# A change to a kernel

A Trainium2 kernel in Tile for eight cores. Each change is traced through the code before it is run; then its result is given, and at the end why.

## The inputs

From the reference program:

~~~python
D_MODEL = 1024
BATCH = 1
SEQ = 256
DEPTH = 2
HEAD_DIM = 64
A_GROUPS = 4
A_CHUNK = 128
A_GROUP_DIM = 128
A_WIDTH = A_GROUPS * A_GROUP_DIM
B_PATTERNS = ((128, 1), (512, 4), (2048, 16))
B_GROUPS = len(B_PATTERNS)
B_HEADS_PER_GROUP = 4
B_WIDTH = B_GROUPS * B_HEADS_PER_GROUP * HEAD_DIM
B_OUT = B_HEADS_PER_GROUP * HEAD_DIM
B_QBLOCK = 128
C_HEADS = 8
C_WIDTH = C_HEADS * HEAD_DIM
C_QBLOCK = 128
N_BRANCH = 3
SPLIT_A = 2 * A_WIDTH
SPLIT_B = SPLIT_A + 3 * B_WIDTH
SPLIT_C = SPLIT_B + 3 * C_WIDTH
IN_COLS = SPLIT_C + N_BRANCH * D_MODEL
D_FF = 2816
EPS = 1e-6
kernel_name = "hybrid_gated_gmlp_dilated_stickbreaking_block"
_first_inputs = setup_float32
_narrow_inputs = setup_float32
~~~

## The kernel

This version passes the check below. Parts that the changes do not touch are left out, as marked.

~~~python
from concourse import mybir, bass
BF = mybir.dt.bfloat16
F32 = mybir.dt.float32
I32 = mybir.dt.int32
ALU = mybir.AluOpType
ACT = mybir.ActivationFunctionType
AX = mybir.AxisListType
EPS = 1e-6
NEG = -1e30
SA, SB, SC = 1024, 3328, 4864
M8 = ("core_a", "core_b", "hbm")
def input_shard_spec():
    spec = {}
    for g in ("ffn1_post_g", "mix_pre_g", "mix_post_g", "ffn2_pre_g", "ffn2_post_g",
              "a_ln_g", "a_ln_b"):
        spec[g] = (None, M8)
    for w in ("ffn1_wo", "ffn2_wo", "w_pa", "w_pb", "w_pc", "w_o"):
        spec[w] = (None, None, M8)
    spec["a_ws"] = (None, ("core_a", "core_b"), None, None)
    spec["a_bs"] = (None, ("core_a", "core_b"), None)
    return spec
def kernel(tc, ins, outs):
    nc = tc.nc
    out = outs[0]
    pid = nc.partition_id()
    with tc.sbuf_pool(name="sb", bufs=1) as pool, tc.sbuf_pool(name="wk", bufs=2) as wk, \
            tc.psum_pool(name="ps", bufs=1) as pp:
        Body(tc, nc, ins, out, pid, pool, wk, pp).run()
class Body:
    def __init__(s, tc, nc, ins, out, pid, pool, wk, pp):
        s.tc, s.nc, s.ins, s.out, s.pid, s.pool, s.wk, s.pp = tc, nc, ins, out, pid, pool, wk, pp
        s.n, s.bi, s.kept, s.live = 0, 5, {}, []
        s.chunks = []
        s.gs2 = s.T([1, 4], F32, 'gs2')
        s.gsb = s.T([1, 8], BF, 'gsb')
    def T(s, shape, dt, name):
        return s.pool.tile(shape, dt, name=name)
    def W(s, shape, dt, tag):
        s.n += 1
        return s.wk.tile(shape, dt, name=f"{tag}_{s.n}", tag=tag, bufs=2 if tag in ("gs", "th", "pp", "aa", "xt", "xg", "xn", "V2", "Rc", "q", "gg") else 1)
    def bank(s, dt=F32, keep=False):
        s.n += 1
        while True:
            s.bi = (s.bi + 1) % 6
            if s.bi not in s.kept.values():
                break
        b = s.pp.tile([128, 512 if dt == F32 else 1024], dt, name=f"bk_{s.n}", tag=f"bk{s.bi}", bufs=1)
        if keep:
            s.kept[id(b)] = s.bi
            s.live.append(b)
        return b
    def free(s, *banks):
        for b in banks:
            del s.kept[id(b)]
    def sc(s, dt=F32):
        s.n += 1
        return s.pp.tile([128, 1024 if dt == F32 else 2048], dt, name=f"sc_{s.n}", tag="sc", bufs=1)
    def load_ffn(s, l, f):
        s.stage = 3 * l + f - (f == 1)
        nc, pid = s.nc, s.pid
        wi, wo = s.ins[f"ffn{f}_wi"], s.ins[f"ffn{f}_wo"]
        g = s.pool.tile([128, 8, 352], BF, name=f"wg{f}{l}", tag="wg", bufs=3)
        u = s.pool.tile([128, 8, 352], BF, name=f"wu{f}{l}", tag="wu", bufs=3)
        o = s.pool.tile([128, 8, 3, 128], BF, name=f"wo{f}{l}", tag="wo", bufs=3)
        def wic(dst, h, off):
            ks = slice(2 * h, 2 * h + 2)
            s.add(0.55, lambda: nc.sync.dma_start(out=dst[:, ks], in_=wi[l, 256 * h:256 * h + 256, bass.ds(pid * 352 + off, 352)].rearrange("(k p) c -> p k c", p=128)))
# ... lines 68 to 71 left out
        def woc(h):
            s.add(0.78, lambda: nc.sync.dma_start(out=o[:, 4 * h:4 * h + 4, 0:2], in_=wv[4 * h:4 * h + 4, 0:256].rearrange("r (p j) c -> p r (j c)", j=2)))
        def woe(h):
            s.add(0.55, lambda: nc.sync.dma_start(out=o[0:96, 4 * h:4 * h + 4, 2], in_=wv[4 * h:4 * h + 4, 256:352].rearrange("r p c -> p r c")))
# ... lines 76 to 81 left out
    def load_mix(s, l):
        s.stage = 3 * l + 1
        nc, pid, ins = s.nc, s.pid, s.ins
        w = s.pool.tile([128, 8, 1280], BF, name=f"win{l}", tag="win", bufs=1)
        src = ins["w_in"]
        def col(dst, base, n):
            s.add(0.73, lambda: nc.sync.dma_start(out=w[:, :, dst:dst + n], in_=src[l, :, bass.ds(base, n)].rearrange("(k p) c -> p k c", p=128)))
        def colh(dst, base, n, h):
            s.add(0.73, lambda: nc.sync.dma_start(out=w[:, 4 * h:4 * h + 4, dst:dst + n], in_=src[l, 512 * h:512 * h + 512, bass.ds(base, n)].rearrange("(k p) c -> p k c", p=128)))
        hd = (pid // 2) * 64
# ... lines 92 to 115 left out
        wo = s.T([128, 8, 128], BF, f"wom{l}")
# ... lines 117 to 119 left out
        return w, wac, wb, wo
    def add(s, cost, fn):
        s.chunks.append((s.stage, cost, fn))
    def need(s, stage):
        while s.chunks and s.chunks[0][0] <= stage + .01:
            s.chunks.pop(0)[2]()
    def pump(s, us, gate=None, hops=1):
        if not s.chunks or us <= 0:
            return
        if gate is not None:
            d = s.gs2[0:1, 0:1] if gate.dtype == F32 else s.gsb[0:1, 0:1]
            s.nc.sync.dma_start(out=d, in_=gate)
            if hops > 1:
                s.nc.sync.dma_start(out=s.gs2[0:1, 2:3] if gate.dtype == F32 else s.gsb[0:1, 4:5], in_=d)
        while s.chunks and us >= s.chunks[0][1] / 2:
            us -= s.chunks[0][1]
            s.chunks.pop(0)[2]()
    GN = ("ffn1_pre_g", "mix_pre_g", "ffn2_pre_g", "ffn1_post_g", "mix_post_g", "ffn2_post_g")
    def setup(s):
        nc, ins = s.nc, s.ins
# ... lines 140 to 142 left out
        for t in range(2):
            nc.sync.dma_start(out=s.xs[:, t], in_=ins["x"][0, 128 * t:128 * t + 128, :])
        nc.scalar.dma_start(out=g8[:], in_=ins["ffn1_pre_g"][0, :].rearrange("(k p) -> k p", k=8))
        s.pump(4.4)
        s.gr = s.T([1, 6, 2, 128], BF, "gr")
        nc.sync.dma_start(out=s.gr[:, 0], in_=ins[s.GN[0]][:, bass.ds(s.pid * 128, 128)].rearrange("(o l) c -> o l c", o=1))
        for i in range(1, 6):
            nc.sync.dma_start(out=s.gr[:, i], in_=ins[s.GN[i]][:, :].rearrange("(o l) c -> o l c", o=1))
        s.gl = s.T([1, 2, 64], BF, "gl")
        nc.sync.dma_start(out=s.gl[:], in_=ins["a_ln_g"][:, :].rearrange("(o l) c -> o l c", o=1))
        s.ws = s.T([128, 2, 128], BF, "ws")
        nc.sync.dma_start(out=s.ws[:], in_=ins["a_ws"][:, 0].rearrange("l t q -> t l q"))
        s.wb2 = s.T([2, 2, 128], BF, "wb2")
        nc.sync.dma_start(out=s.wb2[1:2], in_=ins["a_bs"][:, 0].rearrange("(o l) c -> o l c", o=1))
        s.zb = s.T([128, 512], BF, "zb")
        nc.vector.memset(s.zb[:], 0.0)
        s.lb2 = s.T([2, 2, 64], BF, "lb2")
        nc.vector.memset(s.lb2[:], 1.0)
        nc.sync.dma_start(out=s.lb2[0:1], in_=ins["a_ln_b"][:, :].rearrange("(o l) c -> o l c", o=1))
        s.pump(4.1)
        s.onesf = s.T([128, 128], F32, "onesf")
# ... lines 164 to 170 left out
        s.mh = s.T([128, 2], F32, "mh")
        nc.vector.memset(s.mh[:], -0.5)
        s.idb = s.T([128, 128], BF, "idb")
        nc.vector.tensor_copy(s.idb[:], s.idf[:])
        b = s.bank()
        for _ in range(5):
# ... lines 177 to 192 left out
        s.pre, s.post, s.pn = (s.T([128, 6, 128], F32, n) for n in ("pre", "post", "pn"))
        s.g8 = g8
    def gain_rows(s, g):
# ... lines 196 to 198 left out
        for l in range(2):
# ... lines 200 to 202 left out
            else:
                nc.scalar.copy(dst, b[:, 128 * l:128 * l + 128])
    def setup2a(s):
        nc = s.nc
        s.bm = s.T([128, 3, 256], BF, "bmx")
        vp = nc.vector.partition_id()
        s.x = s.T([128, 2, 128], F32, "x0")
        nc.vector.tensor_copy(s.x[:], s.xs[:, :, bass.ds(vp * 128, 128)])
        s.qb = vp % 2
        s.qoff = s.qb * 128
        for i, g in enumerate((0, 2, 1)):
            nc.vector.tensor_copy(s.bm[:, i], s.bc[:, g, bass.ds(128 - s.qoff, 256)])
        s.wm = s.T([128, 2, 128], BF, "wm")
        for l in range(2):
            nc.gpsimd.affine_select(out=s.wm[:, l], in_=s.ws[:, l], pattern=[[-1, 128]], compare_op=ALU.is_ge, fill=0.0, base=0, channel_multiplier=1)
    def setup2b(s, step):
        nc = s.nc
        if step == 0:
            for g in (3, 1):
                s.gain_rows(g)
            s.wT = s.T([128, 2, 128], BF, "wT")
            b = s.bank(BF)
            for l in range(2):
                nc.tensor.transpose(b[:, 128 * l:128 * l + 128], s.wm[:, l], s.idb[:])
            nc.vector.tensor_copy(s.wT[:], b[:, 0:256])
            for i in (0, 3):
                nc.gpsimd.tensor_tensor(out=s.pn[:, i], in0=s.post[:, i], in1=s.pre[:, i + 1], op=ALU.mult)
        elif step == 1:
            for g in (4, 2):
                s.gain_rows(g)
            b = s.bank()
            nc.tensor.matmul(b[0:1, 0:256], lhsT=s.onesb[:, 0:1], rhs=s.wT[:], start=True, stop=True)
            nc.scalar.copy(s.wb2[0:1], b[0:1, 0:256])
            for i in (1, 4):
                nc.gpsimd.tensor_tensor(out=s.pn[:, i], in0=s.post[:, i], in1=s.pre[:, i + 1], op=ALU.mult)
        else:
            for g in (0, 5):
                s.gain_rows(g)
            s.ga, s.ab = s.T([128, 2, 64], F32, "ga"), s.T([128, 2, 64], F32, "ab")
            b = s.bank()
            nc.tensor.matmul(b[:, 0:128], lhsT=s.onesb[0:1, :], rhs=s.gl[0:1].rearrange("o l c -> o (l c)"), start=True, stop=True)
            nc.scalar.mul(s.ga[:], b[:, 0:128], 0.5)
            b = s.bank()
            for l in range(2):
                nc.tensor.matmul(b[:, 64 * l:64 * l + 64], lhsT=s.wb2[:, l], rhs=s.lb2[:, l], start=True, stop=True)
            nc.scalar.mul(s.ab[:], b[:, 0:128], 0.5)
            nc.gpsimd.tensor_tensor(out=s.pn[:, 2], in0=s.post[:, 2], in1=s.pre[:, 3], op=ALU.mult)
    def warm(s, n, ev):
        nc = s.nc
        b = s.bank()
        for _ in range(n):
            if ev.dtype == F32:
                nc.tensor.matmul(b[0:2, 0:128], lhsT=ev, rhs=s.idf[:], start=True, stop=True)
            else:
                nc.tensor.matmul(b[:, 0:512], lhsT=ev, rhs=s.zb[:], start=True, stop=True)
    def make_exchanges(s):
        names = []
        X, AG, S = [128, 2, 8, 128], [128, 8, 256], [128, 9, 2]
        for i, k in enumerate(("f10", "m0", "f20", "f11", "m1", "f21")):
            if k[0] == "f":
                names += [(f"a{j}{k}", AG, BF, f"act{j}") for j in range(2)]
                names += [(f"a2{t}{k}", X, BF, "act2") for t in range(2)]
            else:
                names += [(f"ln{k}", [128, 8, 4], F32, None), (f"ya{k}", [64, 8, 256], BF, "ya"), (f"yc{k}", AG, BF, "yc"),
                          (f"yb{k}", [64, 8, 128], BF, "yb")]
                names += [(f"mg{t}{k}", X, BF, "mg") for t in range(2)]
            names += [(f"s{k}", S, F32, None)]
            if i < 5:
                names += [(f"t{k}", [128, 8, 4], F32, None), (f"x0{k}", X, BF, f"xg{(i + 1) % 2}"), (f"x1{k}", X, BF, f"xg{(i + 1) % 2}")]
        names += [(f"o{t}", [128, 8, 128], BF, None) for t in range(2)]
        s.ex, bufs = {}, {}
        for i, (n, sh, dt, tag) in enumerate(names):
            tag = n if tag is None else tag
            if tag not in bufs:
                bufs[tag] = s.T(sh, dt, "r_" + tag)
            s.ex[n] = (i, bufs[tag])
        return len(names), [b[:, 0:8] if b.shape[1] == 9 else b[:] for b in bufs.values()]
    def send(s, name, src, dst=None):
        i, buf = s.ex[name]
        o = buf[:] if dst is None else dst(buf)
        inc = s.cc.remote_dma_broadcast_einops(o, src, remote_sem=s.cc.sems[i], repeat="R p f -> S p R f")
        s.cc.wait_inc(s.cc.sems[i], inc, acquire=[o])
        return buf
    def sq_cols(s, src, dst):
        for t in range(2):
            sq = s.W([128, 128], BF, f"sqs{t}")
            s.nc.scalar.activation(sq[:], src[t], ACT.Square, scale=1.0 / 32, accum_out=dst[:, t:t + 1])
        return sq
    def rsum(s, r, tag, n=2):
        o = s.W([128, n], F32, tag)
        s.nc.vector.tensor_reduce(out=o[:], in_=r[:].rearrange("p r f -> p f r"), axis=AX.X, op=ALU.add)
        return o
    def make_R(s):
        s.Rc = s.W([128, 2], F32, "Rc")
        s.nc.gpsimd.tensor_tensor(out=s.Rc[:], in0=s.V2[:], in1=s.mh[:], op=ALU.pow)
    def make_hl(s):
        nc = s.nc
        s.hi, s.lo = s.W([128, 2], BF, "hi"), s.W([128, 2], BF, "lo")
        nc.vector.tensor_copy(s.hi[:], s.Rc[:])
        nc.vector.tensor_tensor(out=s.lo[:], in0=s.Rc[:], in1=s.hi[:], op=ALU.subtract)
    def bcast_R(s, b=None):
        nc = s.nc
        b = s.bank() if b is None else b
        for t in range(2):
            for v, e in ((s.hi, False), (s.lo, True)):
                nc.tensor.matmul(b[:, 128 * t:128 * t + 128], lhsT=v[:, t:t + 1].to_broadcast([128, 128]), rhs=s.idb[:], start=not e, stop=e)
        s.Rb = s.W([128, 256], F32, "Rb")
        nc.scalar.copy(s.Rb[:], b[:, 0:256])
    def xg_send(s, key, xg):
        nc = s.nc
        s.xt = s.W([128, 2, 128], BF, "xt")
        b = [s.bank(), s.bank()]
        for t in range(2):
            nc.tensor.matmul(b[t][:, 0:128], lhsT=xg[t], rhs=s.idb[:], start=True, stop=True)
        nc.vector.tensor_copy(s.xt[:, 0], b[0][:, 0:128])
        X = s.send(f"x0{key}", s.xt[:, 0], lambda b: b[:, 0])
        nc.scalar.copy(s.xt[:, 1], b[1][:, 0:128])
        s.send(f"x1{key}", s.xt[:, 1], lambda b: b[:, 1])
        return X
    def start(s):
        nc = s.nc
        X = s.first[2][:].rearrange("p a b c -> p (a b c)")[:, 0:2048].rearrange("p (t k c) -> p t k c", t=2, k=8)
        sq = s.first[1][:].rearrange("p a b -> p (a b)")
        st = s.T([128, 2], F32, "st0")
# ... lines 327 to 335 left out
        def square(t):
            nc.scalar.activation(sq[:, 1024 * t:1024 * t + 1024], s.xs[:, t], ACT.Square, scale=1.0 / 32, accum_out=st[:, t:t + 1])
# ... lines 338 to 343 left out
        square(1)
        s.free(*bs)
        s.V2 = s.W([128, 2], F32, "V2")
        nc.vector.tensor_scalar(out=s.V2[:], in0=st[:], scalar1=EPS, scalar2=None, op0=ALU.add)
        s.make_R()
        s.make_hl()
        return X
    def residual(s, y, i, key, epsV2, rp):
        nc = s.nc
        last = i == 5
        st = s.T([128, 2], F32, f"st{key}")
        xp = s.W([128, 2, 128], F32, "xp")
        if not last:
            for t in range(2):
                nc.gpsimd.tensor_tensor(out=xp[:, t], in0=s.x[:, t], in1=s.pre[:, i + 1], op=ALU.mult)
        sq = s.sq_cols([b[:, 0:128] for b in y], st)
        r = s.send(f"s{key}", st[:], lambda b: b[:, 0:8])
        rb = s.ex[f"s{key}"][1]
        yg, ygn = (s.W([128, 2, 128], F32, n) for n in ("yg", "ygn"))
        s.warm(7, sq[:])
        s.pump(rp, st[0:1, 1:2])
        if epsV2:
            nc.vector.tensor_scalar(out=rb[:, 8], in0=s.V2[:], scalar1=4 * EPS, scalar2=None, op0=ALU.mult)
        else:
            nc.vector.memset(rb[:, 8], 4 * EPS)
        for t in range(2):
            nc.vector.tensor_tensor(out=yg[:, t], in0=y[t][:, 0:128], in1=s.post[:, i], op=ALU.mult)
        if not last:
            st2 = s.T([128, 4], F32, f"st2{key}")
            for t in range(2):
                sq3 = s.W([128, 128], BF, "sq3")
                nc.scalar.activation(sq3[:], yg[:, t], ACT.Square, scale=1.0 / 32, accum_out=st2[:, 2 + t:3 + t])
            xy = s.W([128, 128], F32, "xy")
            for t in range(2):
                nc.vector.scalar_tensor_tensor(out=xy[:], in0=yg[:, t], scalar=2.0 / 1024, in1=s.x[:, t], op0=ALU.mult, op1=ALU.mult, accum_out=st2[:, t:t + 1])
            r2 = s.send(f"t{key}", st2[:])
            nc.vector.tensor_tensor(out=ygn[:, 0], in0=y[0][:, 0:128], in1=s.pn[:, i], op=ALU.mult)
        v1 = s.rsum(r, "v1")
        if not last:
            nc.vector.tensor_tensor(out=ygn[:, 1], in0=y[1][:, 0:128], in1=s.pn[:, i], op=ALU.mult)
        s.free(*y)
        q = s.W([128, 2], F32, "q")
        for t in range(2):
            nc.gpsimd.tensor_tensor(out=q[:, t:t + 1], in0=v1[:, t:t + 1], in1=s.mh[:, t:t + 1], op=ALU.pow)
        xn = s.W([128, 2, 128], BF if last else F32, "xfin" if last else "xn")
        if last:
            for t in range(2):
                nc.vector.scalar_tensor_tensor(out=xn[:, t], in0=yg[:, t], scalar=q[:, t:t + 1], in1=s.x[:, t], op0=ALU.mult, op1=ALU.add)
                O = s.send(f"o{t}", xn[:, t])
                nc.sync.dma_start(out=s.out[0, 128 * t:128 * t + 128, :].rearrange("p (r d) -> p r d", r=8), in_=O[:])
            return None
        xg = s.W([128, 2, 128], BF, "xg")
        for t in range(2):
            nc.vector.scalar_tensor_tensor(out=xg[:, t], in0=ygn[:, t], scalar=q[:, t:t + 1], in1=xp[:, t], op0=ALU.mult, op1=ALU.add)
        X = s.xg_send(key, [xg[:, t] for t in range(2)])
        s.warm(4, s.xt[:, 1])
        sm = s.rsum(r2, "sm", 4)
        t1, t2, t3 = (s.W([128, 2], F32, n) for n in ("t1", "t2", "t3"))
        nc.vector.tensor_tensor(out=t1[:], in0=sm[:, 2:4], in1=q[:], op=ALU.mult)
        nc.vector.tensor_tensor(out=t2[:], in0=sm[:, 0:2], in1=t1[:], op=ALU.add)
        nc.vector.tensor_tensor(out=t3[:], in0=t2[:], in1=q[:], op=ALU.mult)
        V2 = s.W([128, 2], F32, "V2")
        nc.vector.tensor_tensor(out=V2[:], in0=t3[:], in1=s.V2[:], op=ALU.add)
        s.V2 = V2
        s.make_R()
        for t in range(2):
            nc.vector.scalar_tensor_tensor(out=xn[:, t], in0=yg[:, t], scalar=q[:, t:t + 1], in1=s.x[:, t], op0=ALU.mult, op1=ALU.add)
        s.x = xn
        s.make_hl()
        return X
    def mm8(s, out, lhs, X, t=None):
        for k in range(8):
            rhs = X[:, :, k, :] if t is None else X[:, t, k, :]
            s.nc.tensor.matmul(out, lhsT=lhs(k), rhs=rhs, start=(k == 0), stop=(k == 7))
    def ffn(s, l, f, X, W, pumps, korder=False):
        nc = s.nc
        wg, wu, wo = W
        s.pump(pumps[0], s.V2[0:1, 0:1], 1)
        s.need(3 * l + f - (f == 1))
        key = f"f{f}{l}"
        acts = []
        bgs, bus, gss, ps = [], [], [], []
        def gate(j):
            m = 128 if j < 2 else 96
            gs = s.W([128, 256], F32, "gs")
            nc.vector.tensor_tensor(out=gs[0:m], in0=bgs[j][0:m, 0:256], in1=s.Rb[0:m], op=ALU.mult)
            th = s.W([128, 256], F32, "th")
            nc.scalar.activation(th[0:m], gs[0:m], ACT.Tanh, scale=0.5)
            if j > 0:
                s.pump(pumps[j], th[0:1, 0:1], 1)
            gss.append((gs, th))
        def silu(j):
            m = 128 if j < 2 else 96
            gs, th = gss[j]
            p = s.W([128, 256], F32, "pp")
            nc.vector.scalar_tensor_tensor(out=p[0:m], in0=th[0:m], scalar=1.0, in1=gs[0:m], op0=ALU.add, op1=ALU.mult)
            ps.append(p)
        def out(j):
            a = s.W([128, 256], BF, "aa")
            if j < 2:
                nc.vector.tensor_tensor(out=a[:], in0=ps[j][:], in1=bus[j][:, 0:256], op=ALU.mult)
                acts.append(s.send(f"a{j}{key}", a[:]))
            else:
                for t in range(2):
                    ts = slice(128 * t, 128 * t + 128)
                    nc.vector.tensor_tensor(out=a[0:96, ts], in0=ps[j][0:96, ts], in1=bus[j][0:96, ts], op=ALU.mult)
                    A = s.send(f"a2{t}{key}", a[0:96, ts], lambda b, t=t: b[0:96, t])
                acts.append(A)
                s.pump(pumps[3], a[0:1, 128:129])
            s.free(bgs[j], bus[j])
        M = (128, 128, 96)
        C = (slice(0, 256, 2), slice(1, 256, 2), slice(256, 352))
        for j in range(3):
            bgs.append(s.bank(keep=True))
            bus.append(s.bank(keep=True))
        if korder:
            def part(h, j):
                for b, w in ((bgs[j], wg), (bus[j], wu)):
                    for k in (2 * h, 2 * h + 1):
                        nc.tensor.matmul(b[0:M[j], 0:256], lhsT=w[:, k, C[j]], rhs=X[:, :, k, :], start=(k == 0), stop=(k == 7))
            for h, j in ((0, 0), (0, 1), (1, 0), (1, 1), (0, 2), (1, 2), (2, 0), (2, 1), (2, 2)):
                part(h, j)
            s.bcast_R(s.sc())
            for j in range(3):
                part(3, j)
        else:
            G, U = (lambda k: wg[:, k, C[0]]), (lambda k: wu[:, k, C[0]])
            s.mm8(bgs[0][:, 0:128], G, X, 0)
            s.bcast_R(s.sc())
            s.mm8(bus[0][:, 0:128], U, X, 0)
            s.mm8(bgs[0][:, 128:256], G, X, 1)
            s.mm8(bus[0][:, 128:256], U, X, 1)
            for j in (1, 2):
                s.mm8(bgs[j][0:M[j], 0:256], lambda k: wg[:, k, C[j]], X)
                s.mm8(bus[j][0:M[j], 0:256], lambda k: wu[:, k, C[j]], X)
        for j in range(3):
            gate(j)
            silu(j)
            out(j)
        if l == 0 and f == 1:
            s.setup2a()
            s.setup2b(0)
        s.need(3 * l + f - (f == 1) + .5)
        y = [s.bank(keep=True), s.bank(keep=True)]
        for j in range(3):
            m = M[j]
            for t in range(2):
                for r in range(8):
                    nc.tensor.matmul(y[t][:, 0:128], lhsT=acts[j][0:m, r, 128 * t:128 * t + 128] if j < 2 else acts[j][0:m, t, r, :], rhs=wo[0:m, r, j, :], start=(j == 0 and r == 0), stop=(j == 2 and r == 7))
        return s.residual(y, 3 * l + (0 if f == 1 else 2), key, True, pumps[4])
    def mixer(s, l, X, W, pumps):
        nc = s.nc
        w, wac, wb, wo = W
        key = f"m{l}"
        s.pump(pumps[0], s.V2[0:1, 0:1], 1)
        s.need(3 * l + 1)
        if l == 0:
            s.setup2b(1)
            s.setup2b(2)
        def proj(b, c0, ks=range(8)):
            for k in ks:
                nc.tensor.matmul(b[:, 0:256], lhsT=w[:, k, c0:c0 + 128], rhs=X[:, :, k, :], start=(k == 0), stop=(k == 7))
# ... lines 506 to 508 left out
        t0, t1 = s.W([128, 128], BF, "t0"), s.W([128, 256], BF, "t1")
        t2, t3 = s.W([128, 256], BF, "t2"), s.W([128, 256], BF, "t3")
# ... lines 511 to 513 left out
        bA, b1, b0 = (s.bank(keep=True) for _ in range(3))
        def tok(b, t, n, c0):
            for k in range(8):
                nc.tensor.matmul(b[:, n * t:n * t + n], lhsT=X[:, t, k, :], rhs=w[:, k, c0:c0 + n], start=(k == 0), stop=(k == 7))
        for t in range(2):
            tok(bA, t, 128, 512)
            s.mm8(b1[:, 128 * t:128 * t + 128], lambda k: w[:, k, 128:256], X, t)
            if t == 0:
                s.bcast_R()
            nc.scalar.activation(av[:, t], bA[:, 128 * t:128 * t + 128], ACT.Copy, scale=s.Rc[:, t:t + 1])
            s.mm8(b0[:, 128 * t:128 * t + 128], lambda k: w[:, k, 0:128], X, t)
        b3, b2 = s.bank(keep=True), s.bank(keep=True)
        proj(b3, 384)
        proj(b2, 256)
# ... lines 528 to 576 left out
        th, u = s.W([128, 384], F32, "cth"), s.W([128, 384], F32, "cu")
# ... lines 578 to 586 left out
        sm = s.W([128, 1], F32, "bsum")
# ... lines 588 to 593 left out
        nc.gpsimd.tensor_scalar(out=var2[:], in0=var[:], scalar1=0.0, scalar2=4 * EPS, op0=ALU.max, op1=ALU.add)
        nc.gpsimd.tensor_tensor(out=rl[:], in0=var2[:], in1=s.mh[:], op=ALU.pow)
        nc.vector.tensor_tensor_scan(out=pc[:, 130:386], data0=u[:, 128:384], data1=s.zer[:, 0:256], initial=1.0, op0=ALU.mult, op1=ALU.add)
        nc.vector.tensor_tensor_scan(out=pc[:, 1:129], data0=u[:, 0:128], data1=s.zer[:, 0:128], initial=1.0, op0=ALU.mult, op1=ALU.add)
# ... lines 598 to 637 left out
        YB = s.send(f"yb{key}", pb[:])
# ... lines 639 to 644 left out
        YC = s.send(f"yc{key}", payc[64:128], lambda b: b[64:128])
# ... lines 646 to 654 left out
        YA = s.send(f"ya{key}", paya[:])
# ... lines 656 to 658 left out
        g2 = s.bank(keep=True)
        proj(g2, 1152)
        gt = s.W([128, 3, 256], F32, "gt")
# ... lines 662 to 667 left out
        pC, pB, pA = s.bank(), s.bank(), [s.bank(), s.bank()]
# ... lines 669 to 672 left out
        T = (slice(0, 128), slice(128, 256))
# ... lines 674 to 677 left out
        m1 = s.W([128, 3, 256], F32, "m1")
        for i, (g, b) in ((1, (1, pB)), (0, (2, pC))):
            nc.vector.scalar_tensor_tensor(out=m1[:, i], in0=gt[:, g], scalar=1.0, in1=b[:, 0:256], op0=ALU.add, op1=ALU.mult)
        m2 = s.W([128, 256], F32, "m2")
        nc.vector.tensor_tensor(out=m2[:], in0=m1[:, 0], in1=m1[:, 1], op=ALU.add)
        m3 = s.W([128, 256], BF, "m3")
        for t in range(2):
            ts = T[t]
            nc.vector.scalar_tensor_tensor(out=m1[:, 2, ts], in0=gt[:, 0, ts], scalar=1.0, in1=pA[t][:, 0:128], op0=ALU.add, op1=ALU.mult)
            nc.vector.tensor_tensor(out=m3[:, ts], in0=m2[:, ts], in1=m1[:, 2, ts], op=ALU.add)
            MG = s.send(f"mg{t}{key}", m3[:, ts], lambda b, t=t: b[:, t])
# ... lines 689 to 695 left out
    def run(s):
        n, bufs = s.make_exchanges()
        G = [list(range(8))]
        W = {}
        s.first = [s.pool.tile([128, 8, 352], BF, name=f"first{g}", tag=g, bufs=3) for g in ("wg", "wu")]
        s.first.append(s.pool.tile([128, 8, 3, 128], BF, name="firstwo", tag="wo", bufs=3))
# ... lines 702 to 704 left out
        P = PUMPS
        with s.tc.collective(replica_groups=G, shared_outs=bufs, sems=n) as cc, s.tc.manual_schedule():
            s.cc = cc
            s.setup()
            X = s.start()
            X = s.ffn(0, 1, X, W["f1", 0], P[0], True)
            W["f1", 1] = s.load_ffn(1, 1)
            X = s.mixer(0, X, W["m", 0], P[1])
            W["m", 1] = s.load_mix(1)
            W["f2", 1] = s.load_ffn(1, 2)
            X = s.ffn(0, 2, X, W["f2", 0], P[2])
            X = s.ffn(1, 1, X, W["f1", 1], P[3])
            X = s.mixer(1, X, W["m", 1], P[4])
            s.pump(99)
            X = s.ffn(1, 2, X, W["f2", 1], P[5])
PUMPS = ((0, .7, .7, 2.2, 1.1), (6, 8, 1.1, 1.4, 1.1), (4.4, .6, .6, 1.2, 1.1), (4.4, .6, .6, 1.2, 1.1), (5.5, 4.5, 1.7, 1.4, 1.1), (0, 0, 0, 0, 0))
~~~

## The check

Each version is built for the chip and then run in the instruction-level simulator with its race detector on. The run must end, and the outputs must be finite and agree with the reference within bounds. A version can fail by a data race, a semaphore race, a deadlock, NaN or inf, wrong values, a read of memory that it has not written, or a refusal by the build. The simulator fills memory that was never written with NaN and refuses most reads of bytes that still belong to an earlier tile. Tile gives a tile its slot at its first write; tiles of one tag take their slots in the order in which the code first writes them, while other ready work may be reordered; a deadlock over slots is found when the kernel is built.

## Change 1, to the kernel above

~~~diff
--- before.py
+++ after.py
@@ -37,7 +37,7 @@
         return s.pool.tile(shape, dt, name=name)
     def W(s, shape, dt, tag):
         s.n += 1
-        return s.wk.tile(shape, dt, name=f"{tag}_{s.n}", tag=tag, bufs=2 if tag in ("gs", "th", "pp", "aa", "xt", "xg", "xn", "V2", "Rc", "q", "gg") else 1)
+        return s.wk.tile(shape, dt, name=f"{tag}_{s.n}", tag=tag, bufs=2 if tag in ("gs", "th", "pp", "aa0", "aa1", "aa2", "xt", "xg", "xn", "V20", "V21", "Rc", "q", "gg") else 1)
     def bank(s, dt=F32, keep=False):
         s.n += 1
         while True:
@@ -143,23 +143,23 @@
         for t in range(2):
             nc.sync.dma_start(out=s.xs[:, t], in_=ins["x"][0, 128 * t:128 * t + 128, :])
         nc.scalar.dma_start(out=g8[:], in_=ins["ffn1_pre_g"][0, :].rearrange("(k p) -> k p", k=8))
-        s.pump(4.4)
+        s.pump(7.1)
         s.gr = s.T([1, 6, 2, 128], BF, "gr")
-        nc.sync.dma_start(out=s.gr[:, 0], in_=ins[s.GN[0]][:, bass.ds(s.pid * 128, 128)].rearrange("(o l) c -> o l c", o=1))
-        for i in range(1, 6):
-            nc.sync.dma_start(out=s.gr[:, i], in_=ins[s.GN[i]][:, :].rearrange("(o l) c -> o l c", o=1))
+        for i in (3, 1, 4, 2, 5):
+            nc.scalar.dma_start(out=s.gr[:, i], in_=ins[s.GN[i]][:, :].rearrange("(o l) c -> o l c", o=1))
         s.gl = s.T([1, 2, 64], BF, "gl")
-        nc.sync.dma_start(out=s.gl[:], in_=ins["a_ln_g"][:, :].rearrange("(o l) c -> o l c", o=1))
+        s.wb2 = s.T([2, 2, 128], BF, "wb2")
         s.ws = s.T([128, 2, 128], BF, "ws")
         nc.sync.dma_start(out=s.ws[:], in_=ins["a_ws"][:, 0].rearrange("l t q -> t l q"))
-        s.wb2 = s.T([2, 2, 128], BF, "wb2")
+        nc.sync.dma_start(out=s.gr[:, 0], in_=ins[s.GN[0]][:, bass.ds(s.pid * 128, 128)].rearrange("(o l) c -> o l c", o=1))
         nc.sync.dma_start(out=s.wb2[1:2], in_=ins["a_bs"][:, 0].rearrange("(o l) c -> o l c", o=1))
+        nc.sync.dma_start(out=s.gl[:], in_=ins["a_ln_g"][:, :].rearrange("(o l) c -> o l c", o=1))
         s.zb = s.T([128, 512], BF, "zb")
         nc.vector.memset(s.zb[:], 0.0)
         s.lb2 = s.T([2, 2, 64], BF, "lb2")
         nc.vector.memset(s.lb2[:], 1.0)
         nc.sync.dma_start(out=s.lb2[0:1], in_=ins["a_ln_b"][:, :].rearrange("(o l) c -> o l c", o=1))
-        s.pump(4.1)
+        s.pump(1.5)
         s.onesf = s.T([128, 128], F32, "onesf")
         nc.vector.memset(s.onesf[:], 1.0)
         s.zer = s.T([128, 384], F32, "zer")
@@ -257,18 +257,18 @@
                 nc.tensor.matmul(b[:, 0:512], lhsT=ev, rhs=s.zb[:], start=True, stop=True)
     def make_exchanges(s):
         names = []
-        X, AG, S = [128, 2, 8, 128], [128, 8, 256], [128, 9, 2]
+        X, AG, S = [128, 2, 8, 128], [128, 8, 256], [128, 9, 1]
         for i, k in enumerate(("f10", "m0", "f20", "f11", "m1", "f21")):
             if k[0] == "f":
-                names += [(f"a{j}{k}", AG, BF, f"act{j}") for j in range(2)]
-                names += [(f"a2{t}{k}", X, BF, "act2") for t in range(2)]
+                names += [(f"a{j}{t}{k}", X, BF, f"act{j}") for j in range(3) for t in range(2)]
             else:
                 names += [(f"ln{k}", [128, 8, 4], F32, None), (f"ya{k}", [64, 8, 256], BF, "ya"), (f"yc{k}", AG, BF, "yc"),
                           (f"yb{k}", [64, 8, 128], BF, "yb")]
                 names += [(f"mg{t}{k}", X, BF, "mg") for t in range(2)]
-            names += [(f"s{k}", S, F32, None)]
+            names += [(f"s{t}{k}", S, F32, None) for t in range(2)]
             if i < 5:
-                names += [(f"t{k}", [128, 8, 4], F32, None), (f"x0{k}", X, BF, f"xg{(i + 1) % 2}"), (f"x1{k}", X, BF, f"xg{(i + 1) % 2}")]
+                names += [(f"t{t}{k}", [128, 8, 2], F32, None) for t in range(2)]
+                names += [(f"x{t}{k}", X, BF, f"xg{(i + 1) % 2}") for t in range(2)]
         names += [(f"o{t}", [128, 8, 128], BF, None) for t in range(2)]
         s.ex, bufs = {}, {}
         for i, (n, sh, dt, tag) in enumerate(names):
@@ -283,42 +283,24 @@
         inc = s.cc.remote_dma_broadcast_einops(o, src, remote_sem=s.cc.sems[i], repeat="R p f -> S p R f")
         s.cc.wait_inc(s.cc.sems[i], inc, acquire=[o])
         return buf
-    def sq_cols(s, src, dst):
-        for t in range(2):
-            sq = s.W([128, 128], BF, f"sqs{t}")
-            s.nc.scalar.activation(sq[:], src[t], ACT.Square, scale=1.0 / 32, accum_out=dst[:, t:t + 1])
-        return sq
     def rsum(s, r, tag, n=2):
         o = s.W([128, n], F32, tag)
         s.nc.vector.tensor_reduce(out=o[:], in_=r[:].rearrange("p r f -> p f r"), axis=AX.X, op=ALU.add)
         return o
-    def make_R(s):
-        s.Rc = s.W([128, 2], F32, "Rc")
-        s.nc.gpsimd.tensor_tensor(out=s.Rc[:], in0=s.V2[:], in1=s.mh[:], op=ALU.pow)
-    def make_hl(s):
-        nc = s.nc
-        s.hi, s.lo = s.W([128, 2], BF, "hi"), s.W([128, 2], BF, "lo")
-        nc.vector.tensor_copy(s.hi[:], s.Rc[:])
-        nc.vector.tensor_tensor(out=s.lo[:], in0=s.Rc[:], in1=s.hi[:], op=ALU.subtract)
-    def bcast_R(s, b=None):
-        nc = s.nc
-        b = s.bank() if b is None else b
-        for t in range(2):
-            for v, e in ((s.hi, False), (s.lo, True)):
-                nc.tensor.matmul(b[:, 128 * t:128 * t + 128], lhsT=v[:, t:t + 1].to_broadcast([128, 128]), rhs=s.idb[:], start=not e, stop=e)
+    def make_R(s, t):
+        s.nc.gpsimd.tensor_tensor(out=s.Rc[:, t:t + 1], in0=s.V2[t][:], in1=s.mh[:, t:t + 1], op=ALU.pow)
+    def make_hl(s, t):
+        nc, c = s.nc, slice(t, t + 1)
+        nc.vector.tensor_copy(s.hi[:, c], s.Rc[:, c])
+        nc.vector.tensor_tensor(out=s.lo[:, c], in0=s.Rc[:, c], in1=s.hi[:, c], op=ALU.subtract)
+    def new_R(s):
+        s.Rc, s.hi, s.lo = s.W([128, 2], F32, "Rc"), s.W([128, 2], BF, "hi"), s.W([128, 2], BF, "lo")
         s.Rb = s.W([128, 256], F32, "Rb")
-        nc.scalar.copy(s.Rb[:], b[:, 0:256])
-    def xg_send(s, key, xg):
-        nc = s.nc
-        s.xt = s.W([128, 2, 128], BF, "xt")
-        b = [s.bank(), s.bank()]
-        for t in range(2):
-            nc.tensor.matmul(b[t][:, 0:128], lhsT=xg[t], rhs=s.idb[:], start=True, stop=True)
-        nc.vector.tensor_copy(s.xt[:, 0], b[0][:, 0:128])
-        X = s.send(f"x0{key}", s.xt[:, 0], lambda b: b[:, 0])
-        nc.scalar.copy(s.xt[:, 1], b[1][:, 0:128])
-        s.send(f"x1{key}", s.xt[:, 1], lambda b: b[:, 1])
-        return X
+    def bcast_R(s, t, b):
+        nc, c = s.nc, slice(128 * t, 128 * t + 128)
+        for v, e in ((s.hi, False), (s.lo, True)):
+            nc.tensor.matmul(b[:, c], lhsT=v[:, t:t + 1].to_broadcast([128, 128]), rhs=s.idb[:], start=not e, stop=e)
+        nc.scalar.copy(s.Rb[:, c], b[:, c])
     def start(s):
         nc = s.nc
         X = s.first[2][:].rearrange("p a b c -> p (a b c)")[:, 0:2048].rearrange("p (t k c) -> p t k c", t=2, k=8)
@@ -343,73 +325,104 @@
             nc.scalar.activation(X[:, 1, k], bs[1][:, 128 * k:128 * k + 128], ACT.Copy, scale=g8T[:, k:k + 1])
         square(1)
         s.free(*bs)
-        s.V2 = s.W([128, 2], F32, "V2")
-        nc.vector.tensor_scalar(out=s.V2[:], in0=st[:], scalar1=EPS, scalar2=None, op0=ALU.add)
-        s.make_R()
-        s.make_hl()
+        s.new_R()
+        s.V2 = [s.W([128, 1], F32, f"V2{t}") for t in range(2)]
+        for t in range(2):
+            nc.vector.tensor_scalar(out=s.V2[t][:], in0=st[:, t:t + 1], scalar1=EPS, scalar2=None, op0=ALU.add)
+            s.make_R(t)
+            s.make_hl(t)
         return X
+    def make_xp(s, i):
+        if i < 5:
+            s.xp = s.W([128, 2, 128], F32, "xp")
+            for t in range(2):
+                s.nc.gpsimd.tensor_tensor(out=s.xp[:, t], in0=s.x[:, t], in1=s.pre[:, i + 1], op=ALU.mult)
     def residual(s, y, i, key, epsV2, rp):
         nc = s.nc
         last = i == 5
-        st = s.T([128, 2], F32, f"st{key}")
-        xp = s.W([128, 2, 128], F32, "xp")
-        if not last:
+        st = [s.T([128, 1], F32, f"st{t}{key}") for t in range(2)]
+        st2 = [s.T([128, 2], F32, f"su{t}{key}") for t in range(2)]
+        rs, rt, v1, sq = [None] * 2, [None] * 2, [None] * 2, [None] * 2
+        q = s.W([128, 2], F32, "q")
+        yg = s.W([128, 2, 128], F32, "yg")
+        ygn = None if last else s.W([128, 2, 128], F32, "ygn")
+        xg = None if last else s.W([128, 2, 128], BF, "xg")
+        xn = s.W([128, 2, 128], BF if last else F32, "xfin" if last else "xn")
+        V2 = [s.W([128, 1], F32, f"V2{t}") for t in range(2)]
+        oldV2, oldx = s.V2, s.x
+        for t in range(2):
+            rb = s.ex[f"s{t}{key}"][1]
+            if epsV2:
+                nc.vector.tensor_scalar(out=rb[:, 8], in0=oldV2[t][:], scalar1=4 * EPS, scalar2=None, op0=ALU.mult)
+            else:
+                nc.vector.memset(rb[:, 8], 4 * EPS)
+        def A(t):
+            sq[t] = s.W([128, 128], BF, f"sqs{t}")
+            nc.scalar.activation(sq[t][:], y[t][:, 0:128], ACT.Square, scale=1.0 / 32, accum_out=st[t][:])
+            rs[t] = s.send(f"s{t}{key}", st[t][:], lambda b: b[:, 0:8])
+        def B(t):
+            nc.vector.tensor_tensor(out=yg[:, t], in0=y[t][:, 0:128], in1=s.post[:, i], op=ALU.mult)
+            if last:
+                return
+            sq3 = s.W([128, 128], BF, f"sq3{t}")
+            nc.scalar.activation(sq3[:], yg[:, t], ACT.Square, scale=1.0 / 32, accum_out=st2[t][:, 1:2])
+            nc.vector.tensor_tensor(out=ygn[:, t], in0=y[t][:, 0:128], in1=s.pn[:, i], op=ALU.mult)
+            xy = s.W([128, 128], F32, "xy")
+            nc.vector.scalar_tensor_tensor(out=xy[:], in0=yg[:, t], scalar=2.0 / 1024, in1=oldx[:, t], op0=ALU.mult, op1=ALU.mult, accum_out=st2[t][:, 0:1])
+        def Bs(t):
+            rt[t] = s.send(f"t{t}{key}", st2[t][:])
+        def C(t):
+            v1[t] = s.rsum(rs[t], f"v1{t}", 1)
+            nc.gpsimd.tensor_tensor(out=q[:, t:t + 1], in0=v1[t][:], in1=s.mh[:, t:t + 1], op=ALU.pow)
+        def D(t):
+            nc.vector.scalar_tensor_tensor(out=xg[:, t], in0=ygn[:, t], scalar=q[:, t:t + 1], in1=s.xp[:, t], op0=ALU.mult, op1=ALU.add)
+            b = s.bank()
+            nc.tensor.matmul(b[:, 0:128], lhsT=xg[:, t], rhs=s.idb[:], start=True, stop=True)
+            nc.scalar.copy(s.xt[:, t], b[:, 0:128])
+            return s.send(f"x{t}{key}", s.xt[:, t], lambda b: b[:, t])
+        def E(t):
+            sm = s.rsum(rt[t], f"sm{t}", 2)
+            t2 = s.W([128, 1], F32, f"t2{t}")
+            nc.vector.scalar_tensor_tensor(out=t2[:], in0=sm[:, 1:2], scalar=q[:, t:t + 1], in1=sm[:, 0:1], op0=ALU.mult, op1=ALU.add)
+            nc.vector.scalar_tensor_tensor(out=V2[t][:], in0=t2[:], scalar=q[:, t:t + 1], in1=oldV2[t][:], op0=ALU.mult, op1=ALU.add)
+        def F(t):
+            nc.vector.scalar_tensor_tensor(out=xn[:, t], in0=yg[:, t], scalar=q[:, t:t + 1], in1=oldx[:, t], op0=ALU.mult, op1=ALU.add)
+        A(0)
+        s.pump(rp, st[0][0:1, 0:1])
+        B(0)
+        if last:
+            C(0)
+            A(1)
+            B(1)
             for t in range(2):
-                nc.gpsimd.tensor_tensor(out=xp[:, t], in0=s.x[:, t], in1=s.pre[:, i + 1], op=ALU.mult)
-        sq = s.sq_cols([b[:, 0:128] for b in y], st)
-        r = s.send(f"s{key}", st[:], lambda b: b[:, 0:8])
-        rb = s.ex[f"s{key}"][1]
-        yg, ygn = (s.W([128, 2, 128], F32, n) for n in ("yg", "ygn"))
-        s.warm(7, sq[:])
-        s.pump(rp, st[0:1, 1:2])
-        if epsV2:
-            nc.vector.tensor_scalar(out=rb[:, 8], in0=s.V2[:], scalar1=4 * EPS, scalar2=None, op0=ALU.mult)
-        else:
-            nc.vector.memset(rb[:, 8], 4 * EPS)
-        for t in range(2):
-            nc.vector.tensor_tensor(out=yg[:, t], in0=y[t][:, 0:128], in1=s.post[:, i], op=ALU.mult)
-        if not last:
-            st2 = s.T([128, 4], F32, f"st2{key}")
-            for t in range(2):
-                sq3 = s.W([128, 128], BF, "sq3")
-                nc.scalar.activation(sq3[:], yg[:, t], ACT.Square, scale=1.0 / 32, accum_out=st2[:, 2 + t:3 + t])
-            xy = s.W([128, 128], F32, "xy")
-            for t in range(2):
-                nc.vector.scalar_tensor_tensor(out=xy[:], in0=yg[:, t], scalar=2.0 / 1024, in1=s.x[:, t], op0=ALU.mult, op1=ALU.mult, accum_out=st2[:, t:t + 1])
-            r2 = s.send(f"t{key}", st2[:])
-            nc.vector.tensor_tensor(out=ygn[:, 0], in0=y[0][:, 0:128], in1=s.pn[:, i], op=ALU.mult)
-        v1 = s.rsum(r, "v1")
-        if not last:
-            nc.vector.tensor_tensor(out=ygn[:, 1], in0=y[1][:, 0:128], in1=s.pn[:, i], op=ALU.mult)
-        s.free(*y)
-        q = s.W([128, 2], F32, "q")
-        for t in range(2):
-            nc.gpsimd.tensor_tensor(out=q[:, t:t + 1], in0=v1[:, t:t + 1], in1=s.mh[:, t:t + 1], op=ALU.pow)
-        xn = s.W([128, 2, 128], BF if last else F32, "xfin" if last else "xn")
-        if last:
-            for t in range(2):
-                nc.vector.scalar_tensor_tensor(out=xn[:, t], in0=yg[:, t], scalar=q[:, t:t + 1], in1=s.x[:, t], op0=ALU.mult, op1=ALU.add)
+                if t == 1:
+                    C(1)
+                F(t)
                 O = s.send(f"o{t}", xn[:, t])
                 nc.sync.dma_start(out=s.out[0, 128 * t:128 * t + 128, :].rearrange("p (r d) -> p r d", r=8), in_=O[:])
             return None
-        xg = s.W([128, 2, 128], BF, "xg")
-        for t in range(2):
-            nc.vector.scalar_tensor_tensor(out=xg[:, t], in0=ygn[:, t], scalar=q[:, t:t + 1], in1=xp[:, t], op0=ALU.mult, op1=ALU.add)
-        X = s.xg_send(key, [xg[:, t] for t in range(2)])
-        s.warm(4, s.xt[:, 1])
-        sm = s.rsum(r2, "sm", 4)
-        t1, t2, t3 = (s.W([128, 2], F32, n) for n in ("t1", "t2", "t3"))
-        nc.vector.tensor_tensor(out=t1[:], in0=sm[:, 2:4], in1=q[:], op=ALU.mult)
-        nc.vector.tensor_tensor(out=t2[:], in0=sm[:, 0:2], in1=t1[:], op=ALU.add)
-        nc.vector.tensor_tensor(out=t3[:], in0=t2[:], in1=q[:], op=ALU.mult)
-        V2 = s.W([128, 2], F32, "V2")
-        nc.vector.tensor_tensor(out=V2[:], in0=t3[:], in1=s.V2[:], op=ALU.add)
-        s.V2 = V2
-        s.make_R()
-        for t in range(2):
-            nc.vector.scalar_tensor_tensor(out=xn[:, t], in0=yg[:, t], scalar=q[:, t:t + 1], in1=s.x[:, t], op0=ALU.mult, op1=ALU.add)
-        s.x = xn
-        s.make_hl()
+        s.xt = s.W([128, 2, 128], BF, "xt")
+        s.V2, s.x = V2, xn
+        Bs(0)
+        C(0)
+        A(1)
+        s.warm(3, sq[0][:])
+        X = D(0)
+        E(0)
+        B(1)
+        s.free(*y)
+        C(1)
+        Bs(1)
+        s.new_R()
+        s.make_R(0)
+        s.warm(3, sq[1][:])
+        D(1)
+        s.make_hl(0)
+        F(0)
+        E(1)
+        s.make_R(1)
+        F(1)
+        s.make_hl(1)
         return X
     def mm8(s, out, lhs, X, t=None):
         for k in range(8):
@@ -418,87 +431,102 @@
     def ffn(s, l, f, X, W, pumps, korder=False):
         nc = s.nc
         wg, wu, wo = W
-        s.pump(pumps[0], s.V2[0:1, 0:1], 1)
+        i = 3 * l + (0 if f == 1 else 2)
+        s.pump(pumps[0], s.V2[0][0:1, 0:1])
         s.need(3 * l + f - (f == 1))
         key = f"f{f}{l}"
-        acts = []
-        bgs, bus, gss, ps = [], [], [], []
-        def gate(j):
-            m = 128 if j < 2 else 96
-            gs = s.W([128, 256], F32, "gs")
-            nc.vector.tensor_tensor(out=gs[0:m], in0=bgs[j][0:m, 0:256], in1=s.Rb[0:m], op=ALU.mult)
-            th = s.W([128, 256], F32, "th")
-            nc.scalar.activation(th[0:m], gs[0:m], ACT.Tanh, scale=0.5)
-            if j > 0:
-                s.pump(pumps[j], th[0:1, 0:1], 1)
-            gss.append((gs, th))
-        def silu(j):
-            m = 128 if j < 2 else 96
-            gs, th = gss[j]
-            p = s.W([128, 256], F32, "pp")
-            nc.vector.scalar_tensor_tensor(out=p[0:m], in0=th[0:m], scalar=1.0, in1=gs[0:m], op0=ALU.add, op1=ALU.mult)
-            ps.append(p)
-        def out(j):
-            a = s.W([128, 256], BF, "aa")
-            if j < 2:
-                nc.vector.tensor_tensor(out=a[:], in0=ps[j][:], in1=bus[j][:, 0:256], op=ALU.mult)
-                acts.append(s.send(f"a{j}{key}", a[:]))
-            else:
-                for t in range(2):
-                    ts = slice(128 * t, 128 * t + 128)
-                    nc.vector.tensor_tensor(out=a[0:96, ts], in0=ps[j][0:96, ts], in1=bus[j][0:96, ts], op=ALU.mult)
-                    A = s.send(f"a2{t}{key}", a[0:96, ts], lambda b, t=t: b[0:96, t])
-                acts.append(A)
-                s.pump(pumps[3], a[0:1, 128:129])
-            s.free(bgs[j], bus[j])
+        acts = [None] * 3
         M = (128, 128, 96)
         C = (slice(0, 256, 2), slice(1, 256, 2), slice(256, 352))
-        for j in range(3):
-            bgs.append(s.bank(keep=True))
-            bus.append(s.bank(keep=True))
+        def tanh(gs, m, n, tag):
+            th = s.W([128, n], F32, tag)
+            nc.scalar.activation(th[0:m], gs, ACT.Tanh, scale=0.5)
+            return th
+        def silu2(th, gs, m, n, tag):
+            p = s.W([128, n], F32, tag)
+            nc.vector.scalar_tensor_tensor(out=p[0:m], in0=th[0:m], scalar=1.0, in1=gs, op0=ALU.add, op1=ALU.mult)
+            return p
+        def out(j, t, p, u):
+            m = M[j]
+            a = s.W([128, 128], BF, f"aa{j}")
+            nc.vector.tensor_tensor(out=a[0:m], in0=p, in1=u, op=ALU.mult)
+            acts[j] = s.send(f"a{j}{t}{key}", a[0:m], lambda b: b[0:m, t])
+            return a
         if korder:
+            bgs, bus = [], []
+            for j in range(3):
+                bgs.append(s.bank(keep=True))
+                bus.append(s.bank(keep=True))
             def part(h, j):
                 for b, w in ((bgs[j], wg), (bus[j], wu)):
                     for k in (2 * h, 2 * h + 1):
                         nc.tensor.matmul(b[0:M[j], 0:256], lhsT=w[:, k, C[j]], rhs=X[:, :, k, :], start=(k == 0), stop=(k == 7))
             for h, j in ((0, 0), (0, 1), (1, 0), (1, 1), (0, 2), (1, 2), (2, 0), (2, 1), (2, 2)):
                 part(h, j)
-            s.bcast_R(s.sc())
+            b = s.sc()
+            for t in range(2):
+                s.bcast_R(t, b)
             for j in range(3):
                 part(3, j)
+            for j in range(3):
+                m = M[j]
+                gs = s.W([128, 256], F32, "gs")
+                nc.vector.tensor_tensor(out=gs[0:m], in0=bgs[j][0:m, 0:256], in1=s.Rb[0:m], op=ALU.mult)
+                p = silu2(tanh(gs[0:m], m, 256, "th"), gs[0:m], m, 256, "pp")
+                for t in range(2):
+                    c = slice(128 * t, 128 * t + 128)
+                    a = out(j, t, p[0:m, c], bus[j][0:m, c])
+                if j > 0:
+                    s.pump(pumps[j], a[0:1, 0:1])
+                s.free(bgs[j], bus[j])
+            s.setup2a()
         else:
-            G, U = (lambda k: wg[:, k, C[0]]), (lambda k: wu[:, k, C[0]])
-            s.mm8(bgs[0][:, 0:128], G, X, 0)
-            s.bcast_R(s.sc())
-            s.mm8(bus[0][:, 0:128], U, X, 0)
-            s.mm8(bgs[0][:, 128:256], G, X, 1)
-            s.mm8(bus[0][:, 128:256], U, X, 1)
-            for j in (1, 2):
-                s.mm8(bgs[j][0:M[j], 0:256], lambda k: wg[:, k, C[j]], X)
-                s.mm8(bus[j][0:M[j], 0:256], lambda k: wu[:, k, C[j]], X)
-        for j in range(3):
-            gate(j)
-            silu(j)
-            out(j)
-        if l == 0 and f == 1:
-            s.setup2a()
+            for t in range(2):
+                P = [s.bank(keep=True) for _ in range(3)]
+                def grp(b, c0, w, j):
+                    for k in range(8):
+                        nc.tensor.matmul(b[0:M[j], c0:c0 + 128], lhsT=w[:, k, C[j]], rhs=X[:, t, k, :], start=(k == 0), stop=(k == 7))
+                grp(P[0], 0, wg, 0)
+                grp(P[0], 128, wg, 1)
+                s.bcast_R(t, s.sc())
+                grp(P[1], 0, wu, 0)
+                grp(P[1], 128, wg, 2)
+                grp(P[2], 0, wu, 1)
+                grp(P[2], 128, wu, 2)
+                Rt = s.Rb[:, 128 * t:128 * t + 128]
+                gs = s.W([128, 256], F32, "gs")
+                nc.vector.tensor_tensor(out=gs[:].rearrange("p (j c) -> p j c", j=2), in0=P[0][:, 0:256].rearrange("p (j c) -> p j c", j=2), in1=Rt.unsqueeze(1).to_broadcast([128, 2, 128]), op=ALU.mult)
+                p = silu2(tanh(gs[:], 128, 256, "th"), gs[:], 128, 256, "pp")
+                g2 = s.W([128, 128], F32, "gs2")
+                nc.vector.tensor_tensor(out=g2[0:96], in0=P[1][0:96, 128:256], in1=Rt[0:96], op=ALU.mult)
+                th2 = tanh(g2[0:96], 96, 128, "th2")
+                out(0, t, p[:, 0:128], P[1][:, 0:128])
+                out(1, t, p[:, 128:256], P[2][:, 0:128])
+                p2 = silu2(th2, g2[0:96], 96, 128, "pp2")
+                a = out(2, t, p2[0:96], P[2][0:96, 128:256])
+                s.free(*P)
+                s.pump(pumps[1 + t], a[0:1, 0:1])
+                if t == 0:
+                    s.make_xp(i)
+        if korder:
             s.setup2b(0)
+            s.make_xp(i)
         s.need(3 * l + f - (f == 1) + .5)
         y = [s.bank(keep=True), s.bank(keep=True)]
-        for j in range(3):
-            m = M[j]
-            for t in range(2):
+        for t in range(2):
+            for j in range(3):
                 for r in range(8):
-                    nc.tensor.matmul(y[t][:, 0:128], lhsT=acts[j][0:m, r, 128 * t:128 * t + 128] if j < 2 else acts[j][0:m, t, r, :], rhs=wo[0:m, r, j, :], start=(j == 0 and r == 0), stop=(j == 2 and r == 7))
-        return s.residual(y, 3 * l + (0 if f == 1 else 2), key, True, pumps[4])
+                    nc.tensor.matmul(y[t][:, 0:128], lhsT=acts[j][0:M[j], t, r, :], rhs=wo[0:M[j], r, j, :], start=(j == 0 and r == 0), stop=(j == 2 and r == 7))
+            if korder and t == 0:
+                s.setup2b(1)
+        return s.residual(y, i, key, True, pumps[3])
     def mixer(s, l, X, W, pumps):
         nc = s.nc
         w, wac, wb, wo = W
         key = f"m{l}"
-        s.pump(pumps[0], s.V2[0:1, 0:1], 1)
+        s.pump(pumps[0], s.V2[0][0:1, 0:1])
         s.need(3 * l + 1)
         if l == 0:
-            s.setup2b(1)
             s.setup2b(2)
         def proj(b, c0, ks=range(8)):
             for k in ks:
@@ -515,16 +543,16 @@
         def tok(b, t, n, c0):
             for k in range(8):
                 nc.tensor.matmul(b[:, n * t:n * t + n], lhsT=X[:, t, k, :], rhs=w[:, k, c0:c0 + n], start=(k == 0), stop=(k == 7))
+        b3, b2 = s.bank(keep=True), s.bank(keep=True)
         for t in range(2):
             tok(bA, t, 128, 512)
-            s.mm8(b1[:, 128 * t:128 * t + 128], lambda k: w[:, k, 128:256], X, t)
+            for b, c0 in ((b1, 128), (b0, 0), (b3, 384), (b2, 256)):
+                s.mm8(b[:, 128 * t:128 * t + 128], lambda k: w[:, k, c0:c0 + 128], X, t)
             if t == 0:
-                s.bcast_R()
+                b = s.bank()
+                for v in range(2):
+                    s.bcast_R(v, b)
             nc.scalar.activation(av[:, t], bA[:, 128 * t:128 * t + 128], ACT.Copy, scale=s.Rc[:, t:t + 1])
-            s.mm8(b0[:, 128 * t:128 * t + 128], lambda k: w[:, k, 0:128], X, t)
-        b3, b2 = s.bank(keep=True), s.bank(keep=True)
-        proj(b3, 384)
-        proj(b2, 256)
         x2 = s.W([128, 2, 128], F32, "vx2")
         nc.scalar.activation(x2[:], av[:], ACT.Square)
         nc.vector.tensor_tensor(out=t1[:], in0=b1[:, 0:256], in1=s.Rb[:], op=ALU.mult)
@@ -593,6 +621,7 @@
         nc.gpsimd.tensor_tensor(out=var[:], in0=mm[:, 2:4], in1=msq[:], op=ALU.subtract)
         nc.gpsimd.tensor_scalar(out=var2[:], in0=var[:], scalar1=0.0, scalar2=4 * EPS, op0=ALU.max, op1=ALU.add)
         nc.gpsimd.tensor_tensor(out=rl[:], in0=var2[:], in1=s.mh[:], op=ALU.pow)
+        s.make_xp(3 * l + 1)
         nc.vector.tensor_tensor_scan(out=pc[:, 130:386], data0=u[:, 128:384], data1=s.zer[:, 0:256], initial=1.0, op0=ALU.mult, op1=ALU.add)
         nc.vector.tensor_tensor_scan(out=pc[:, 1:129], data0=u[:, 0:128], data1=s.zer[:, 0:128], initial=1.0, op0=ALU.mult, op1=ALU.add)
         ri = s.W([128, 1], F32, "ri")
@@ -676,14 +705,14 @@
                 nc.tensor.matmul(pA[t][:, 0:128], lhsT=wac[0:64, r, :], rhs=YA[:, r, T[t]], start=(r == 0), stop=(r == 7))
         s.warm(4, s.zb[:, 0:128])
         m1 = s.W([128, 3, 256], F32, "m1")
-        for i, (g, b) in ((1, (1, pB)), (0, (2, pC))):
-            nc.vector.scalar_tensor_tensor(out=m1[:, i], in0=gt[:, g], scalar=1.0, in1=b[:, 0:256], op0=ALU.add, op1=ALU.mult)
+        nc.vector.scalar_tensor_tensor(out=m1[:, 1], in0=gt[:, 1], scalar=1.0, in1=pB[:, 0:256], op0=ALU.add, op1=ALU.mult)
         m2 = s.W([128, 256], F32, "m2")
-        nc.vector.tensor_tensor(out=m2[:], in0=m1[:, 0], in1=m1[:, 1], op=ALU.add)
         m3 = s.W([128, 256], BF, "m3")
         for t in range(2):
             ts = T[t]
+            nc.vector.scalar_tensor_tensor(out=m1[:, 0, ts], in0=gt[:, 2, ts], scalar=1.0, in1=pC[:, ts], op0=ALU.add, op1=ALU.mult)
             nc.vector.scalar_tensor_tensor(out=m1[:, 2, ts], in0=gt[:, 0, ts], scalar=1.0, in1=pA[t][:, 0:128], op0=ALU.add, op1=ALU.mult)
+            nc.vector.tensor_tensor(out=m2[:, ts], in0=m1[:, 0, ts], in1=m1[:, 1, ts], op=ALU.add)
             nc.vector.tensor_tensor(out=m3[:, ts], in0=m2[:, ts], in1=m1[:, 2, ts], op=ALU.add)
             MG = s.send(f"mg{t}{key}", m3[:, ts], lambda b, t=t: b[:, t])
         s.pump(pumps[3], m3[0:1, 128:129])
@@ -717,4 +746,4 @@
             X = s.mixer(1, X, W["m", 1], P[4])
             s.pump(99)
             X = s.ffn(1, 2, X, W["f2", 1], P[5])
-PUMPS = ((0, .7, .7, 2.2, 1.1), (6, 8, 1.1, 1.4, 1.1), (4.4, .6, .6, 1.2, 1.1), (4.4, .6, .6, 1.2, 1.1), (5.5, 4.5, 1.7, 1.4, 1.1), (0, 0, 0, 0, 0))
+PUMPS = ((0, .7, .7, 1.1), (6, 6, 1.7, 1.4, 1.1), (3.3, .6, 1.1, 1.1), (2.9, .7, 1.4, 1.1), (5.5, 4.5, 1.7, 1.1, .5), (0, 0, 0, 0))
~~~

### Trace

1. The diff in order.
- `W`: two-slot tags become `aa0..aa2`, `V20`, `V21`.
- `setup`: pumps 7.1 and 1.5; gain rows 3,1,4,2,5 load on the scalar queue, row 0 on sync; `wb2`, `gl` reorder.
- `make_exchanges`: act sends split by token half, `s` and `t` split by `t`, S is [128, 9, 1].
- `sq_cols`, `xg_send` removed; `make_R`, `make_hl`, `bcast_R` work on one column; `new_R` allocates `Rc`, `hi`, `lo`, `Rb`.
- `start`: `V2` is a list of two [128, 1] tiles.
- `make_xp` added; `residual` rewritten as A to F per half.
- `ffn`: three kept banks per half instead of six; `setup2b(1)` moves between the two y halves.
- `mixer`: `b3`, `b2` allocated early and filled by halves; `make_xp`; `m1`, `m2` by halves.
- `PUMPS`: four entries per FFN row.

2. Are all gain rows still written? `for i in (3, 1, 4, 2, 5)` plus `s.gr[:, 0]` covers 0 to 5. `wb2[1:2]`, `gl`, `ws`, `lb2[0:1]` each keep a writer. The names `s.gr` and `s.wb2` are created before their DMAs. Nothing is missing.

3. Semaphore count. The old count was 8+10+8+8+10+5+2 = 51. The new FFN stage has 6+2+2+2 = 12, a mixer 4+2+2+2+2 = 12, the last FFN 8, outputs 2: 60+8+2 = 70. The Trainium skill gives 256 per core. Every name has its own index, and each is sent once: `a{j}{t}`, `s{t}`, `t{t}`, `x{t}`, `o{t}`. No wait can be met by another exchange's increment.

4. Shapes of the sends. `b[0:m, t]` of [128, 2, 8, 128] is [m, 8, 128] for a source [m, 128]. For `s`, `b[:, 0:8]` is [128, 8, 1] for [128, 1]. The test `b.shape[1] == 9` still picks out both `s` buffers. `rb[:, 8]` is [128, 1], matching `oldV2[t][:]`; `rsum(rs[t], ..., 1)` reduces nine values, all written: eight remote, one by VectorE before the send.

5. Can a peer overwrite `act` while it is still being read? Consecutive FFNs are f20 and f11. A peer's `a00f11` contracts X over all eight `k`, so it needs `x0f20` from every core. That comes from `D(0)`, which needs `q[:, 0:1]`, hence every core's `s0`, hence y[0] complete. y[0] is what reads `acts[j][..., 0, r, :]`. Half 1 follows the same way through `D(1)` and y[1]. The halves are disjoint bytes, so the split dependency matches the split reads.

6. And the `xg` buffers? `x0` of stage i+2 overwrites `xg` used in stage i+1. It requires every core's `s0` of stage i+2, which follows that core's y[0] matmuls of that stage. The half-1 matmuls of stage i+1 were issued before those on TensorE; the skill states that MATMULs start and complete in program order. The read is therefore over.

7. `residual` names and order. `st2[t]`: column 1 is the ScalarE sum of squares, column 0 the `xy` sum. `E` forms (sm1·q + sm0)·q + oldV2, the old `t1`, `t2`, `t3`, `V2` chain exactly. `s.V2, s.x = V2, xn` happens before `E` and `F`, but these use `oldV2` and `oldx`. `ygn[:, t]` is written in `B(t)` before `D(t)`; `xt` is created before `D(0)`. On the last stage `D`, `E` and `Bs` are not called, and `V2` and `st2` are merely unwritten and unread.

8. Is `xp` written in time? i=0: `make_xp` after `setup2a` (writes `s.x`) and `setup2b(0)` (gain rows 3 and 1 give pre[1]). i=1: in mixer 0, pre[2] from `setup2b(1)` in the first FFN. i=2: pre[3] from `setup2b(2)` at the head of mixer 0. The rest come later, and i=5 is skipped. `gain_rows` is partly left out; its index mapping is the one the printed `pn` products require. `pn[1]` is also ready, since `setup2b(1)` moved earlier.

9. Is there a slot cycle? `hi`, `lo`, `Rb`, `yg`, `ygn`, `xp`, `gs2`, `th2`, `pp2` have one slot. New `hi` is first written in `make_hl(0)`; the old one was last read by `bcast_R` earlier. New `Rb` is first written in the next stage's `bcast_R`. `gs2` of t=0 is last read by `p2` before t=1 writes. `V20` has two slots: start's, then f10's; the third write needs start's released, whose last readers are `E` and `rb` of f10. `xp` is rewritten after `D(1)`. Each old reader precedes the new writer in code.

10. Remote waits: `C(0)` needs `s0` from peers, sent in their `A(0)`; `E(0)` needs `t0`, sent in `Bs(0)` before it; `D(1)` needs `s1`, sent in `A(1)` before it. All eight cores run one order in which each send precedes its wait, so no cycle forms.

11. PSUM banks. korder holds six kept banks, and `s.bank()` there would loop for ever; inside that span only `s.sc()` is called, and `setup2b(0)` comes after all `free` calls. Otherwise three are kept, then two y. In the mixer five are kept, and `b = s.bank()` takes the sixth. Whether the left-out lines before it keep another is unseen, but the same five were kept later in the old code. The free bank used for the broadcast is a different one (sixth instead of fourth); the left-out lines decide how the rotation goes on.

12. Accumulation: P[0] columns 0 and 128 share a bank, but `grp` finishes one group of eight before the next `start`, and the skill says `first_mm` clears bits, not data. P[1], P[2] and the mixer halves likewise. In `bcast_R` with a shared `b`, the copy of half 0 meets the matmul of half 1 in one bank; Tile serializes same-bank pairs of two engines within a tensor.

13. Operands: `gs` reads PSUM P[0] and a broadcast SBUF `Rt` (step 0 in a free dim), one PSUM input. `out` reads SBUF `p` and PSUM `u`. `gpsimd` ops touch only SBUF. For j=2 only 0:96 is written and read throughout.

14. Token-half layout: lhsT `acts[j][0:M[j], t, r, :]` is features by 128 tokens, rhs `wo[..., r, j, :]` is the same pairing. `PUMPS` rows: FFN reads indices 0 to 3 (four entries), mixer rows keep five. Space grows by about 3 KiB in small tiles; the total cannot be formed from the printed lines.

15. Weighing: no fault was followed to a failure. The riskiest access is a peer's write of `a{j}0f11` into `act`, closed by `D(0)` depending on `q[:, 0:1]` and so on y[0] everywhere. Remaining doubts are bank rotation in the left-out mixer lines and SBUF space. The forecast is that it passes.

Verdict before the run: it passes the check (chance of passing: 75 in 100).

### Result

The version passed the check.

## Why change 1 passed

A near version read memory that it had not written, or went out of bounds:

~~~text
concourse.bass_interp.WorkerFailure: Worker process crashed during simulation: 1 (exit code 1), 2 (exit code 1), 3 (exit code 1), 7 (exit code 1), 8 (exit code 1)
Worker 1 raised RuntimeError: Attempt to read data for sbuf tensor pre_250 (id: 75) accessed memory that's uninitialized
(The other workers' errors are in this exception's `raised`, and on stderr.)
~~~

From that version to this one:

~~~diff
--- before.py
+++ after.py
@@ -481,5 +481,4 @@
                 s.free(bgs[j], bus[j])
             s.setup2a()
-            s.make_xp(i)
         else:
             for t in range(2):
@@ -512,4 +511,5 @@
         if korder:
             s.setup2b(0)
+            s.make_xp(i)
         s.need(3 * l + f - (f == 1) + .5)
         y = [s.bank(keep=True), s.bank(keep=True)]
~~~

The place where the near version broke is the moved `xp` product. `make_xp(0)` runs `in0=s.x[:, t], in1=s.pre[:, i + 1]`, so it reads column 1 of `pre`. `setup2a` makes `s.x` but writes no column of `pre`. In the first FFN that column comes from `setup2b(0)`, whose loop `for g in (3, 1)` calls `s.gain_rows(g)`; `GN[1]` is `mix_pre_g`. The body of `gain_rows` is partly left out, but `setup2b(0)` itself then uses `s.pre[:, i + 1]` for i = 0.

This version calls `s.setup2b(0)` and then `s.make_xp(i)`. The near version called `s.make_xp(i)` straight after `s.setup2a()`, before any such writer. Its message names `pre_250` as read uninitialized. The message does not name the instruction, but the place of the `make_xp` call is all that differs between the two versions, and `pre` is one of the two tensors that the call reads. Tile takes dependencies from accesses already traced, so a read traced before its writer waits for nothing.

In the older kernel the same product stood in `residual`, after `setup2b(0)`, which protected it. Later calls also follow their rows: `pre` column 2 after `setup2b(1)`, column 3 after `setup2b(2)`. The early `act` rewrite is held by `q[:, t:t + 1]`, which needs every core's sum for that half, since reads of the acquired buffer wait for its count.

The trace in hindsight. The forecast was right. Step 8 decided it: it placed `make_xp` after `setup2b(0)` and named `pre[1]`, the tensor in the near version's message. Recounted: 51 old exchanges, 70 new, below 256; FFN pump rows of four entries, indices 0 to 3; six kept banks under `korder` with only `s.sc()` called inside. Step 1's "three kept banks per half instead of six" fits only the path without `korder`; step 11 counts the six that `korder` still keeps. Step 8 rests partly on the left-out body of `gain_rows`; step 11 left the rotation in unseen mixer lines open, and step 14 could form no space total. The pass settles both doubts for the simulator and build. No chip run is shown.

To carry over. When a product is moved earlier out of a routine, list each operand's writer and check that the call which fills it, here `setup2b(0)` for `pre`, is traced before the new place.
